# Two-layer transformer with dual attention mixer, dense FFN and routed experts

A Trainium2 kernel in Tile, and a series of changes to it. Each change is traced through the code, then its result is given.

The kernel carries 256 tokens of width 1024 through two layers; the first ends in a dense feed-forward block and the second in eight routed experts. The large weights arrive by nc.sync DMAs into raw tiles, and, except in rest, split turns each into a float32r high part on ScalarE and a remainder on VectorE, so that TensorE sums several products per block in PSUM. In moe, each job streams one expert's up and down blocks; end then splits the down result, spreads it over token rows with the back matrices and adds it, scaled by gates, to acc. The generators chain and merge set the order in which the jobs' code is written: places 0, 2, 3 and 4 in a row, then place 1 interleaved with 5, 6 and 7. Tile orders the accesses through dependencies and per-tag slots; experts_ps uses mm=4, tp=1 and aux=3, which is all eight banks given by the Trainium skill's page "PSUM — Partial Sum Buffer".

## The inputs

The reference program's inputs, by name, type and shape:

~~~text
x: float32 [1, 256, 1024]
ln_in_g: float32 [1024]
ln_in_b: float32 [1024]
w_in: float32 [2, 1024, 5128]
b_fgate: float32 [2, 8]
lam_q1: float32 [2, 64]
lam_k1: float32 [2, 64]
lam_q2: float32 [2, 64]
lam_k2: float32 [2, 64]
subln_g: float32 [2, 128]
w_branch_fox: float32 [2, 512, 1024]
w_branch_diff: float32 [2, 512, 1024]
w_out: float32 [2, 1024, 1024]
ln_mix_g: float32 [2, 1024]
ln_mix_b: float32 [2, 1024]
rel_bias: float32 [32, 4]
w_ffn_gate_up: float32 [1, 1024, 5632]
w_ffn_down: float32 [1, 2816, 1024]
w_router: float32 [1, 1024, 8]
w_expert_gate_up: float32 [1, 8, 1024, 7168]
w_expert_down: float32 [1, 8, 3584, 1024]
ln_ffn_g: float32 [2, 1024]
ln_ffn_b: float32 [2, 1024]
~~~

## The kernel

This version passes the check below. Parts that the changes do not touch are left out, as marked.

~~~python
import math
from contextlib import ExitStack
import numpy as np
import concourse.bass as bass
from concourse import mybir
F32 = mybir.dt.float32
F32R = mybir.dt.float32r
BF = mybir.dt.bfloat16
I32 = mybir.dt.int32
AF = mybir.ActivationFunctionType
OP = mybir.AluOpType
AX = mybir.AxisListType.X
D = 1024
S = 256
DEPTH = 2
KT = D // 128
FOX = 512
D_FF = 2816
FK = D_FF // 128
NE = 8
FE = 3584
ALPHA = (2.0 * DEPTH) ** 0.25
EPS = 1e-5
BIG = -1e30
C_FQ, C_FK, C_FV, C_FG = 0, 512, 1024, 1536
C_DQ, C_DK, C_DV, C_GA, C_GB = 1544, 2056, 2568, 3080, 4104
PW = 2048
# ... lines 28 to 48 left out
class Body:
    def __init__(self, ctx, tc, a):
        self.tc, self.nc, self.a = tc, tc.nc, a
        self.const = ctx.enter_context(tc.tile_pool(name="const", bufs=1))
        self.wp = ctx.enter_context(tc.tile_pool(name="wp", bufs=3))
        self.keep = ctx.enter_context(tc.tile_pool(name="keep", bufs=2))
        self.dram = ctx.enter_context(tc.tile_pool(name="scr", bufs=1, space=bass.MemoryType.DRAM))
        self.nraw, self.nw = 4, 3
        self.extra, self.turn = None, 0
    def bank(self, tag, bufs):
        return self.ps.tile([128, 512], F32, name=tag, tag=tag, bufs=bufs)
    def side(self, ctx, name):
        return ctx.enter_context(self.tc.tile_pool(name=name, bufs=1, side="right", reuse_waits="tile"))
    def banks(self, ctx, name, **banks):
        self.nb = banks
        self.ps = ctx.enter_context(self.tc.tile_pool(name=name, bufs=1, space=bass.MemoryType.PSUM, reuse_waits="tile"))
    def mm_bank(self):
        return self.bank("mm", self.nb["mm"])
    def tp_bank(self):
        return self.bank("tp", self.nb["tp"])
    def aux_bank(self):
        return self.bank("aux", self.nb["aux"])
    def o_bank(self):
        return self.bank("o", self.nb["o"])
    def mm(self, out, lhsT, rhs, start, stop):
        self.nc.tensor.matmul(out, lhsT, rhs, start=start, stop=stop)
    def gran(self, name, dt=F32):
        return self.wk.tile([128, 1024], dt, name=name, tag="g", bufs=self.ng)
    def hgran(self, name, dt=F32):
        return self.keep.tile([128, 1024], dt, name=name, tag="hT", bufs=4)
    def hrow(self, name, dt=F32):
        return self.keep.tile([128, D], dt, name=name, tag="h", bufs=4)
    def raw(self):
        pool, n = self.wp, self.nraw
        if self.extra:
            self.turn = (self.turn + 1) % (self.nraw + self.extra[1])
            if self.turn >= self.nraw:
                pool, n = self.extra
        return pool.tile([128, PW], F32, name="raw", tag="raw", bufs=n)
    def piece(self, src, behind=False):
        nc = self.nc
        A, B = src.shape[1], src.shape[2]
        n = A * B
        raw = self.raw()
        nc.sync.dma_start(raw[:, :n].rearrange("p (a b) -> p a b", b=B), src)
        hi = self.wp.tile([128, PW], F32R, name="whi", tag="whi", bufs=self.nw)
        lo = self.wp.tile([128, PW], F32R, name="wlo", tag="wlo", bufs=self.nw)
        with ExitStack() as ctx:
            if behind:
                for ins in self.hold:
                    ctx.enter_context(self.tc.issue_after(ins.ins))
            self.split(hi[:, :n], lo[:, :n], raw[:, :n])
        return (hi[:, :n].rearrange("p (a b) -> p a b", b=B),
                lo[:, :n].rearrange("p (a b) -> p a b", b=B))
    def tok(self, out, xT, k0, w, t, c0, c1, first, last):
        wh, wl = w
        n = wh.shape[1]
        xh, xl = xT
        for i in range(n):
            h = xh(k0 + i, t)
            self.mm(out, h, wh[:, i, c0:c1], first and i == 0, False)
            self.mm(out, h, wl[:, i, c0:c1], False, False)
            self.mm(out, xl(k0 + i, t), wh[:, i, c0:c1], False, last and i == n - 1)
    def feat(self, out, xT, k0, w, c0):
        wh, wl = w
        n = wh.shape[1]
        xh, xl = xT
        for i in range(n):
            h = xh(k0 + i, None)
            self.mm(out, wl[:, i, c0:c0 + 128], h, i == 0, False)
            self.mm(out, wh[:, i, c0:c0 + 128], h, False, False)
            self.mm(out, wh[:, i, c0:c0 + 128], xl(k0 + i, None), False, i == n - 1)
    def split(self, hi, lo, src):
        return (self.nc.scalar.activation(hi, src, AF.Copy),
                self.nc.vector.tensor_sub(lo, src, hi.bitcast(F32)))
    def wide(self, name, gran):
        t = {}
# ... lines 126 to 128 left out
        def get(part):
            def f(kt, tt):
                g = t[part, kt // 4]
                c = (kt % 4) * 256
                if tt is None:
                    return g[:, c:c + 256]
                return g[:, c + tt * 128:c + tt * 128 + 128]
            return f
        return t, (get("h"), get("l"))
    def put_T(self, parts, src, tt):
        b = self.tp_bank()
        for i in range(4):
            self.nc.tensor.transpose(b[:, i * 128:(i + 1) * 128], src[:, i * 128:(i + 1) * 128], self.ident)
        cut = [p.rearrange("p (k s) -> p k s", s=256)[:, :, tt * 128:(tt + 1) * 128] for p in parts]
        return self.split(cut[0], cut[1], b.rearrange("p (k s) -> p k s", s=128))
    def rsqrt(self, v, n):
        nc = self.nc
        y, q, m = (self.keep.tile([128, 4], F32, name=f"rs_{i}", bufs=4)[:, :n] for i in "yqm")
        nc.vector.tensor_scalar(y.bitcast(I32), v.bitcast(I32), -0.5, float(0x5F3759DF), op0=OP.mult, op1=OP.add)
        nc.vector.tensor_scalar(m, v, -0.5, None, op0=OP.mult)
        for _ in range(3):
            if n == 1:
                nc.vector.scalar_tensor_tensor(q, y, m, y, op0=OP.mult, op1=OP.mult)
            else:
                nc.vector.tensor_mul(q, y, y)
                nc.vector.tensor_mul(q, q, m)
            nc.vector.scalar_tensor_tensor(y, q, 1.5, y, op0=OP.add, op1=OP.mult)
        return y
    def gb_load(self, g, b, tag):
        nc = self.nc
        out = []
        for ap in (g, b):
            halves = []
            for hf in range(2):
                x = self.wk.tile([128, 512], F32, name="ln_gb", tag=tag[0], bufs=tag[1])
                nc.sync.dma_start(x, bass.AP(tensor=ap.tensor, offset=ap.offset + hf * 512, ap=[[0, 128], [1, 512]]))
                halves.append(x)
            out.append(halves)
        return out
    def ln_tile(self):
        return self.keep.tile([128, 2, 6], F32, name="ln_st", bufs=4)
    def ln_stats(self, r, st, hf):
        self.nc.vector.bn_stats(out=st[:, hf], in_=r[:, hf * 512:(hf + 1) * 512])
    def ln_apply(self, r, st, gb, then):
        nc = self.nc
        mv = self.keep.tile([128, 2], F32, name="ln_mv")
        nc.vector.bn_aggr(out=mv, in_=st)
        ve = self.keep.tile([128, 1], F32, name="ln_ve")
# ... lines 177 to 184 left out
    def setup(self):
        nc, a, c = self.nc, self.a, self.const
        pool = nc.gpsimd
        def pattern(name, shape, dt, base_val, cmp, fill, base, step, mult, tag=None):
            if tag:
                x = self.wk.tile([128, 512], dt, name=name, tag=tag, bufs=2)[:, :shape[1]]
            else:
                x = c.tile(shape, dt, name=name)
            pool.memset(x, base_val)
            pool.affine_select(out=x, in_=x, compare_op=cmp, fill=fill, base=base,
                               pattern=[[step, shape[1]]], channel_multiplier=mult)
            return x
# ... lines 197 to 201 left out
        self.identb = c.tile([128, 128], BF, name="identb")
        nc.vector.tensor_copy(self.identb, self.ident)
        self.fold = c.tile([128, 64], F32, name="fold")
        nc.vector.tensor_add(self.fold, self.ident[:, 0:64], self.ident[:, 64:128])
        self.antir = c.tile([128, 128], F32R, name="antir")
        nc.vector.tensor_copy(self.antir, anti)
        self.maskb = c.tile([128, 128], BF, name="maskb")
        nc.vector.tensor_copy(self.maskb, mask)
        self.belowb = c.tile([128, 128], BF, name="belowb")
        nc.vector.tensor_copy(self.belowb, below)
        self.onesb = c.tile([128, 128], BF, name="onesb")
        pool.memset(self.onesb, 1.0)
        self.iota = c.tile([128, 128], F32, name="iota")
        pool.iota(self.iota, pattern=[[1, 128]], base=0, channel_multiplier=0,
                  allow_small_or_imprecise_dtypes=True)
        self.iota2 = c.tile([128, 128], F32, name="iota2")
        pool.iota(self.iota2, pattern=[[0, 2], [1, 64]], base=0, channel_multiplier=0,
                  allow_small_or_imprecise_dtypes=True)
        self.tri8 = c.tile([128, 8, 8], F32, name="tri8")
# ... lines 221 to 224 left out
        for t in range(2):
            x = c.tile([128, 128], F32, name=f"lx{t}")
            pool.memset(x, 0.0)
            self.lx.append(x)
        self.rows = c.tile([128, 30], F32, name="rows")
        nc.gpsimd.dma_start(self.rows, a["c_rows"])
    def setup_bias(self):
        nc, a, c = self.nc, self.a, self.const
        rel = self.at.tile([32, 4], F32, name="rel", bufs=1)
        nc.gpsimd.dma_start(rel, a["rel_bias"])
        hot = self.wk.tile([128, 512], F32, name="hot", tag="p", bufs=2)
        nc.gpsimd.dma_start(hot[:32, :384], a["c_band"][0:32])
        far = self.wk.tile([128, 512], F32, name="far", tag="p", bufs=2)
# ... lines 238 to 240 left out
        band = self.at.tile([128, 512], F32, name="band", tag="pT", bufs=2)
        nc.vector.tensor_add(band[:4, :384], b[:4, :384], far[:4, :384])
        scr = self.dram.tile([4, 384], F32, name="scr")
# ... lines 244 to 247 left out
        hi = self.at.tile([128, 4, 256], F32R, name="bias_h", bufs=1)
        lo = self.at.tile([128, 4, 256], F32R, name="bias_l", bufs=1)
        self.split(hi.rearrange("p h k -> p (h k)"), lo.rearrange("p h k -> p (h k)"), full)
        self.bias = (hi, lo)
    def mixer_small(self, l):
        nc, a = self.nc, self.a
        def bc(ap, n, name):
            x = self.at.tile([128, n], F32, name=name, bufs=1)
            nc.gpsimd.dma_start(x, bass.AP(tensor=ap.tensor, offset=ap.offset, ap=[[0, 128], [1, n]]))
            return x
# ... lines 258 to 261 left out
        s2 = self.at.tile([128, 2], F32, name="lam_s", bufs=1)
# ... lines 263 to 266 left out
        neg = self.at.tile([128, 1], F32, name="lam_n", bufs=1)
# ... lines 268 to 270 left out
    def forget(self, x):
        nc = self.nc
        def tmp(i):
            return self.at.tile([128, 2, 8], F32, name=f"fg{i}", bufs=1)
# ... lines 275 to 291 left out
        ch = self.wk.tile([128, 512], F32R, name="cum_h", tag="p2", bufs=2)[:, :256]
        cl = self.wk.tile([128, 512], F32, name="cum_l", tag="p2", bufs=2)[:, :256]
        self.split(ch, cl, cum[:, :256])
        r = self.rows
        L = self.at.tile([128, 256], F32R, name="cum_L", bufs=1)
        R = self.at.tile([128, 256], F32, name="cum_R", bufs=1)
# ... lines 298 to 302 left out
        RA = []
# ... lines 304 to 309 left out
    def softmax(self, b, n, w, tag):
        nc = self.nc
        b3 = b.rearrange("p (n w) -> p n w", w=w)
        m = self.at.tile([128, 4], F32, name="sm_m", bufs=4)
        nc.vector.tensor_reduce(m[:, :n], b3, axis=AX, op=OP.max, negate=True)
        p = self.wk.tile([128, 512], F32, name="p", tag=tag, bufs=2)
        s = self.at.tile([128, 4], F32, name="sm_s", bufs=4)
        for i in range(n):
            nc.scalar.activation(p[:, i * w:(i + 1) * w], b3[:, i], AF.Exp, bias=m[:, i:i + 1],
                                 accum_out=s[:, i:i + 1])
        return p, s
    def blocks_T(self, p):
        b = self.tp_bank()
        for i in range(4):
            self.nc.tensor.transpose(b[:, i * 128:(i + 1) * 128], p[:, i * 128:(i + 1) * 128], self.ident)
        pT = self.at.tile([128, 512], F32, name="pT", tag="pT", bufs=2)
        self.nc.scalar.activation(pT, b, AF.Copy)
        return pT
    def mixer(self, l, xT):
# ... lines 329 to 340 left out
        fg = self.at.tile([128, 2, 8], F32, name="fg", bufs=1)
        for t in range(2):
            v["f", t] = self.at.tile([128, 512], F32, name="fv", tag="v", bufs=4)
# ... lines 344 to 346 left out
        qk = {}
        def proj(nm, c0, scale):
            qk[nm] = self.gran(nm)
            for i in range(2):
                wpc = self.piece(w[:, :, c0 + 256 * i:c0 + 256 * i + 256])
                b = self.mm_bank()
                for j in range(2):
                    self.feat(b[:, j * 256:(j + 1) * 256], xT, 0, wpc, j * 128)
                nc.scalar.activation(qk[nm][:, i * 512:(i + 1) * 512], b, AF.Copy, scale=scale)
                yield
            qk[nm] = qk[nm].rearrange("p (j s) -> p j s", s=256)
        def values():
            dps = {}
            for i in range(2):
                wpc = self.piece(w[:, 4 * i:4 * i + 4, C_DV:C_DV + 512])
                for t in range(2):
                    if i == 0:
                        dps[t] = self.mm_bank()
                    self.tok(dps[t], xT, 4 * i, wpc, t, 0, 512, i == 0, i == 1)
                yield
            for t in range(2):
                v["d", t] = self.at.tile([128, 512], F32, name="dv", tag="v", bufs=4)
                nc.scalar.activation(v["d", t], dps[t], AF.Copy)
        def beside(main, side, skip):
            for n, _ in enumerate(main):
                if n >= skip:
                    next(side, None)
            for _ in side:
                pass
# ... lines 376 to 378 left out
        L, RA = self.forget(fg)
        yts = {}
        def y_tile():
            return self.at.tile([128, 512], F32, name="y", tag="y", bufs=2)
        def y_T(half):
            if half not in yts:
                yts[half] = [self.gran("yT", F32R) for _ in range(2)]
            return yts[half]
        def fox():
            for t in range(2):
                o = self.o_bank()
                si = self.at.tile([128, 8], F32, name="fsum", bufs=2)
# ... lines 391 to 420 left out
        def diff():
            for t in range(2):
                o = self.o_bank()
                kw = 128 * (t + 1)
                for g, n in ([(0, 4)] if t == 0 else [(0, 2), (2, 2)]):
                    pp = []
                    for c in range(2):
# ... lines 428 to 435 left out
                        r = self.at.tile([128, 4], F32, name="sm_r", bufs=4)
# ... lines 437 to 456 left out
                ss = self.at.tile([128, 4], F32, name="ss", bufs=2)
# ... lines 458 to 469 left out
        def gating(i):
            for nm, c0 in (("a", C_GA), ("b", C_GB)):
                wpc = self.piece(w[:, :, c0 + 256 * i:c0 + 256 * i + 256])
                b = self.mm_bank()
                for j in range(2):
                    self.feat(b[:, j * 256:(j + 1) * 256], xT, 0, wpc, j * 128)
                nc.scalar.activation(gate[nm, i // 2][:, (i % 2) * 512:(i % 2) * 512 + 512], b, AF.Tanh, scale=0.5)
                yield
# ... lines 478 to 485 left out
        for i in range(2):
            wpc = [self.piece(wb[j][:, :, 512 * i:512 * i + 512]) for j in range(2)]
            for jp in range(2):
                parts = []
                for br in range(2):
# ... lines 491 to 493 left out
                    m = self.wk.tile([128, 512], F32, name="mrg", tag=("p", "p2")[br], bufs=2)
# ... lines 495 to 513 left out
        def load(i, hf):
            k0, n = cuts[i]
            pcs[i, hf] = self.piece(w[:, k0:k0 + n, hf * 512:hf * 512 + 512])
        def go(i, hf, t):
            if i == 0:
                ps[t, hf] = self.aux_bank() if hf else self.mm_bank()
            last = i == len(cuts) - 1
            self.tok(ps[t, hf], xT, cuts[i][0], pcs[i, hf], t, 0, 512, i == 0, last)
            if last:
                cs = slice(hf * 512, hf * 512 + 512)
                self.nc.vector.scalar_tensor_tensor(r[t][:, cs], h[t][:, cs], ALPHA, ps[t, hf], op0=OP.mult, op1=OP.add)
                self.ln_stats(r[t], st[t], hf)
        def norm(t):
            if t == 0:
                out.extend(self.wide("hT", self.hgran))
            return self.ln_apply(r[t], st[t], gb,
                                 lambda hf: self.put_T([out[0][p, hf] for p in "hl"], r[t][:, hf * 512:(hf + 1) * 512], t))
# ... lines 531 to 544 left out
    def ffn(self, xT):
# ... lines 546 to 548 left out
        for i in range(11):
# ... lines 550 to 555 left out
            if i == 0:
                pcs = [self.piece(w[:, :, c0:c0 + 256], c0 > 0) for c0 in (0, D_FF)]
                for t in range(2):
# ... lines 559 to 561 left out
                    s = self.wk.tile([128, 512], F32, name="silu", tag="p", bufs=2)
# ... lines 563 to 577 left out
            s = self.wk.tile([128, 512], F32, name="silu", tag="p", bufs=2)
# ... lines 579 to 582 left out
        def get(part):
            def f(kt, t):
                c = (kt % 4) * 256 + t * 128
                return hg[part, kt // 4][:, c:c + 128]
            return f
        return get("h"), get("l")
    def route(self, xT, h):
        nc, a = self.nc, self.a
        V = nc.vector
        def small(name, shape, dt=F32):
            return self.wk.tile(shape, dt, name=name, bufs=1)
# ... lines 594 to 604 left out
        hot = [self.wk.tile([128, 9, 128], F32, name=f"hot{t}", bufs=1) for t in range(2)]
        x0 = [self.mm_bank() for _ in range(2)]
        for t in range(2):
# ... lines 608 to 615 left out
            lgT = self.wk.tile([8, 128], F32, name="lgT", bufs=2)
# ... lines 617 to 620 left out
            eq = self.wk.tile([128, 64], F32, name="rk_eq", bufs=2)
            gt = self.wk.tile([128, 64], F32, name="rk_gt", bufs=2)
# ... lines 623 to 628 left out
            rank = self.wk.tile([128, 8], F32, name="rank", bufs=2)
# ... lines 630 to 639 left out
            for kt in range(KT):
                self.mm(x0[kt // 4][:, (kt % 4) * 128:(kt % 4) * 128 + 128], h[t][:, kt * 128:(kt + 1) * 128],
                        hot[t][:, 0], t == 0 and kt % 4 == 0, t == 1 and kt % 4 == 3)
        x = [self.hgran("x" + p, F32R) for p in "hl"]
        for q in range(2):
            self.split(x[0][:, q * 512:q * 512 + 512], x[1][:, q * 512:q * 512 + 512], x0[q])
        yield hot, [lambda kt, _, g=g: g[:, kt * 128:(kt + 1) * 128] for g in x]
        pb = self.aux_bank()
        self.mm(pb[:, 0:8], self.onesb, selb[:, 0:8], True, False)
        self.mm(pb[:, 0:8], self.onesb, selb[:, 8:16], False, True)
        V.tensor_copy(cnt, pb[:, 0:8])
        m = small("rt_m", [128, 2])
        V.tensor_reduce(m, lg, axis=AX, op=OP.max, negate=True)
        comb = small("comb", [128, 2, 8])
        for t in range(2):
# ... lines 655 to 663 left out
        V.tensor_tensor(cmp, key[:, None, :].to_broadcast([128, 8, 8]),
                        key[:, :, None].to_broadcast([128, 8, 8]), op=OP.is_gt)
        place = small("place", [128, 8])
        V.tensor_reduce(place, cmp, axis=AX, op=OP.add)
        at = small("at", [128, 8, 8])
        V.tensor_tensor(at, self.iota[:, 0:8, None].to_broadcast([128, 8, 8]),
                        place[:, None, :].to_broadcast([128, 8, 8]), op=OP.is_equal)
        def by_place(name, src):
            x = small("bp_t", [128, 8, 8])
            V.tensor_tensor(x, at, src[:, None, :].to_broadcast([128, 8, 8]), op=OP.mult)
            y = small(name, [128, 8])
            V.tensor_reduce(y, x, axis=AX, op=OP.add)
            return y
# ... lines 677 to 691 left out
        for t in range(2):
# ... lines 693 to 697 left out
            V.tensor_scalar(hot[t][:, 8], self.iota2, far[:, t:t + 1], None, op0=OP.is_equal)
        yield eidi, pos, gates, overi, mxi
    def gather(self, h, hot, idx, packed):
        w = 64 if packed else 128
        if packed:
            x = self.hgran("xp", F32R).rearrange("p (k s) -> p k s", s=128)
        else:
            x = [self.hgran("x" + p, F32R) for p in "hl"]
        for q in range(2):
# ... lines 707 to 712 left out
            if packed:
                ks = slice(4 * q, 4 * q + 4)
                self.split(x[:, ks, 0:64], x[:, ks, 64:128], bk[:, :256].rearrange("p (k s) -> p k s", s=64))
            else:
                cs = slice(q * 512, q * 512 + 512)
                self.split(x[0][:, cs], x[1][:, cs], bk)
        if packed:
            return lambda kt: x[:, kt]
        return [lambda kt, _, g=g: g[:, kt * 128:(kt + 1) * 128] for g in x]
    def tile_mm(self, out, packed, x, k0, w, c0, first, last):
        if not packed:
            return self.tok(out, x, k0, w, 0, c0, c0 + 512, first, last)
        n = w[0].shape[1]
        for i in range(n):
            for j, part in enumerate(w):
                self.mm(out, x(k0 + i), part[:, i, c0:c0 + 512], first and i + j == 0, last and i == n - 1 and j == 1)
    def hidden(self, bks, packed, slots):
        nc = self.nc
        pool, tag, n_buf = slots
        if not packed:
            s = self.wk.tile([128, 512], F32, name="silu", tag="silu", bufs=4)
# ... lines 734 to 738 left out
            h = [pool.tile([128, 512], F32R, name="eh", tag=tag, bufs=n_buf) for _ in range(2)]
            self.split(h[0], h[1], tb)
            return h
        tb = self.tp_bank()
        for n, bk in enumerate(bks):
            s = self.wk.tile([128, 512], F32, name="rows", tag="silu", bufs=4)
            nc.scalar.activation(s, bk, AF.Copy)
            for i in range(4):
                self.mm(tb[:, 256 * n + i * 64:256 * n + (i + 1) * 64], s[:, i * 128:(i + 1) * 128], self.fold, True, True)
        s = self.wk.tile([128, 512], F32, name="silu", tag="silu", bufs=4)[:, :256]
        nc.scalar.activation(s, tb[:, :256], AF.Silu)
        nc.vector.tensor_mul(s, s, tb[:, 256:512])
        h = pool.tile([128, 512], F32R, name="eh", tag=tag, bufs=n_buf).rearrange("p (k s) -> p k s", s=128)
        self.split(h[:, :, 0:64], h[:, :, 64:128], s.rearrange("p (k s) -> p k s", s=64))
        return h
    def job(self, wg, wd, tiles, gates, place, hot, acc, banks):
        nc = self.nc
        hid = [[] for _ in tiles]
        dn = {}
        backs = []
        up_bank, dn_bank, out_bank = banks
        def up(c):
            bks = [[] for _ in tiles]
            for j, c0 in enumerate((512 * c, FE + 512 * c)):
                for i in range(2):
                    wpc = self.piece(wg(i, c0))
                    for n, (packed, x, _, _) in enumerate(tiles):
                        if i == 0:
                            bks[n].append(up_bank())
                        self.tile_mm(bks[n][-1], packed, x(), 4 * i, wpc, 0, i == 0, i == 1)
                    if i + j == 2:
                        for n, (packed, _, _, slots) in enumerate(tiles):
                            hid[n].append(self.hidden(bks[n], packed, slots))
                    yield 1
        def down(hf, i):
            wpc = self.piece(wd(hf, i))
            for n, (packed, _, _, _) in enumerate(tiles):
                hs = hid[n]
                if packed:
                    x = lambda kt: hs[kt // 4][:, kt % 4]
                else:
                    x = [lambda kt, _, p=p: hs[kt // 4][p][:, (kt % 4) * 128:(kt % 4) * 128 + 128] for p in range(2)]
                if i == 0:
                    dn[hf, n] = dn_bank()
                self.tile_mm(dn[hf, n], packed, x, 4 * i, wpc, 0, i == 0, i == 6)
            yield 1
        def end(hf):
            ys = []
            for n in range(len(tiles)):
                y = [self.wk.tile([128, 512], F32R, name="y", tag="y", bufs=self.ny) for _ in range(2)]
                self.split(y[0], y[1], dn[hf, n])
                ys.append(y)
            last = 2 * len(tiles) - 1
            cs = slice(hf * 512, hf * 512 + 512)
            for t in range(2):
                bk = out_bank()
                k = 0
                for n in range(len(tiles)):
                    for part in ys[n]:
                        self.mm(bk, backs[n][:, t * 128:(t + 1) * 128], part, k == 0, k == last)
                        k += 1
                nc.vector.scalar_tensor_tensor(acc[t][:, cs], bk, gates()[t][:, place:place + 1], acc[t][:, cs],
                                               op0=OP.mult, op1=OP.add)
        def ups():
            for c in range(7):
                yield from up(c)
        def back():
            for n, (packed, _, idx, _) in enumerate(tiles):
                tb = self.tp_bank()
                for t in range(2):
                    nc.tensor.transpose(tb[:, t * 128:(t + 1) * 128], hot[t][:, idx], self.ident)
                x = self.wk.tile([128, 256], F32R, name="back", tag="back", bufs=3)
                nc.scalar.activation(x, tb[:, :256], AF.Copy)
                backs.append(x)
        def downs():
            for hf in range(2):
                for i in range(7):
                    yield from down(hf, i)
                    if hf == 0 and i == 2:
                        back()
                    if hf == 1 and i == 1:
                        end(0)
        return ups(), downs(), lambda: end(1)
    def moe(self, ctx, h, xT, g, b):
        nc, a, tc = self.nc, self.a, self.tc
        wg = a["w_expert_gate_up"][0]
        wd = a["w_expert_down"][0]
        def weights(e):
            if isinstance(e, int):
                sg, sd = wg[e], wd[e]
                sg = sg.rearrange("(k p) n -> p k n", p=128)
                sd = sd.rearrange("(k p) n -> p k n", p=128)
            else:
                sg = wg[bass.ds(e, 1)].rearrange("o (k p) n -> p (o k) n", p=128)
                sd = wd[bass.ds(e, 1)].rearrange("o (k p) n -> p (o k) n", p=128)
            return (lambda i, c0: sg[:, 4 * i:4 * i + 4, c0:c0 + 512]), (lambda hf, i: sd[:, 4 * i:4 * i + 4, hf * 512:hf * 512 + 512])
        def lazy(idx, packed, *slots):
            box = []
            def get():
                if not box:
                    box.append(self.gather(h, hot, idx, packed))
                return box[0]
            return packed, get, idx, slots
        self.banks(ctx, "experts_ps", mm=4, tp=1, aux=3)
        eh = self.wk, "eh", self.neh
        routing = self.route(xT, h)
        hot, x0 = next(routing)
        acc = []
        for t in range(2):
            y = self.hrow(f"acc{t}")
            nc.vector.tensor_scalar(y, h[t], ALPHA, None, op0=OP.mult)
            acc.append(y)
        got = {}
        eid = {0: NE - 1}
        tiles = {0: [(False, lambda: x0, 0, eh)]}
        for place in (2, 3, 4):
            tiles[place] = [lazy(place, False, *eh)]
        def chain(places, banks):
            end = None
            for k, place in enumerate(places):
                if place:
                    eid[place] = nc.sync.value_load(got["eidi"][0:1, place:place + 1], min_val=0, max_val=NE - 1)
                up, down, next_end = self.job(*weights(eid[place]), tiles[place], lambda: got["gates"], place, hot, acc, banks)
                for n, z in enumerate(up):
                    if n == 1 and end:
                        end()
                    yield z
                for n, z in enumerate(down):
                    if n == 4 and k + 1 < len(places):
                        tiles[places[k + 1]][0][1]()
                    yield z
                end = next_end
            yield end
        def run(steps, n=None):
            for z in steps:
                if callable(z):
                    return z
                if n is not None:
                    n -= 1
                    if n == 0:
                        return
        def merge(x, y, nx, ny, lead):
            i = j = 0
            while i < nx or j < ny:
                if i < nx and i * (ny - lead) <= j * nx:
                    i += 1
                    yield next(x)
                else:
                    j += 1
                    yield next(y)
        one = chain((0, 2, 3, 4), (self.mm_bank, self.aux_bank, self.mm_bank))
        run(one, 4)
        eidi, pos, gates, overi, mxi = next(routing)
        got["gates"], got["eidi"] = gates, eidi
        run(one, 4 * 42 - 4 - 6)
        self.later.close()
        self.extra = None
        slots = self.side(self.later, "group")
        tiles[1] = [lazy(1, False, *eh), lazy(8, True, slots, "far", 7)]
        for place in (5, 6, 7):
            tiles[place] = [lazy(place, True, slots, "near", 7)]
        for place in (1, 5):
            for x in tiles[place]:
                x[1]()
        last = run(one)
        big = chain((1,), (self.mm_bank,) * 3)
        small = chain((5, 6, 7), (self.aux_bank,) * 3)
        for n, z in enumerate(merge(big, small, 43, 127, 8)):
            if n == 1:
                last()
            if callable(z):
                z()
        self.overflow(h, hot, pos, gates, overi, mxi, weights, eid, acc)
        gb = self.gb_load(g, b, ("eh", self.neh))
        for t in range(2):
            st = self.ln_tile()
            for hf in range(2):
                self.ln_stats(acc[t], st, hf)
            def store(hf):
                cs = slice(hf * 512, hf * 512 + 512)
                nc.sync.dma_start(a["out"][t * 128:(t + 1) * 128, cs], acc[t][:, cs])
            self.ln_apply(acc[t], st, gb, store)
    def overflow(self, h, hots, pos, gates, overi, mxi, weights, eid, acc):
        nc, tc = self.nc, self.tc
        n = nc.values_load(mxi[0:1, 0:1], min_val=-S, max_val=S)
        with tc.If(n > 0):
            for place, base in ((0, 128), (1, 192), (2, 128), (3, 128), (5, 64), (6, 64), (7, 64)):
                more = nc.values_load(overi[0:1, place:place + 1], min_val=-S, max_val=S)
                with tc.If(more > 0):
                    self.rest(h, pos, gates, weights(NE - 1 if place == 0 else eid[place]), place, base, acc)
    def rest(self, h, pos, gates, w, place, base, acc):
        nc = self.nc
        wg, wd = w
        col = self.wk.tile([128, 2], F32, name="o_col", bufs=1)
        hot = []
        hb = self.tp_bank()
        for t in range(2):
            nc.vector.tensor_scalar(col[:, t:t + 1], pos[t][:, place:place + 1], -float(base), None, op0=OP.add)
            x = self.wk.tile([128, 512], F32, name="o_hot", tag="eh", bufs=self.neh)
            nc.vector.tensor_scalar(x[:, :128], self.iota, col[:, t:t + 1], None, op0=OP.is_equal)
            nc.tensor.transpose(hb[:, t * 128:(t + 1) * 128], x[:, :128], self.ident)
            hot.append(x)
        back = self.wk.tile([128, 256], F32, name="o_back", tag="back", bufs=3)
        nc.vector.tensor_copy(back, hb[:, :256])
# ... lines 943 to 952 left out
        for c in range(7):
            bks = []
            for c0 in (512 * c, FE + 512 * c):
                bk = self.mm_bank()
                for i in range(2):
                    raw = self.raw()
                    w3 = raw[:, :2048].rearrange("p (a b) -> p a b", b=512)
                    nc.sync.dma_start(w3, wg(i, c0))
                    for k in range(4):
                        kt = 4 * i + k
                        self.mm(bk, xT[:, kt * 128:(kt + 1) * 128], w3[:, k], kt == 0, kt == KT - 1)
                bks.append(bk)
            s = self.wk.tile([128, 512], F32, name="silu", tag="silu", bufs=4)
            nc.scalar.activation(s, bks[0], AF.Silu)
# ... lines 967 to 970 left out
            x = self.wk.tile([128, 512], F32, name="o_h", tag="eh", bufs=self.neh)
            nc.scalar.activation(x, tb, AF.Copy)
            hT.append(x)
        for hf in range(2):
            dn = self.aux_bank()
            for i in range(7):
                raw = self.raw()
                w3 = raw[:, :2048].rearrange("p (a b) -> p a b", b=512)
                nc.sync.dma_start(w3, wd(hf, i))
                for k in range(4):
                    self.mm(dn, hT[i][:, k * 128:(k + 1) * 128], w3[:, k], i + k == 0, i == 6 and k == 3)
            cs = slice(hf * 512, hf * 512 + 512)
            y = self.wk.tile([128, 512], F32, name="o_y", tag="eh", bufs=self.neh)
            nc.scalar.activation(y, dn, AF.Copy)
            for t in range(2):
                bk = self.mm_bank()
                self.mm(bk, back[:, t * 128:(t + 1) * 128], y, True, True)
                nc.vector.scalar_tensor_tensor(acc[t][:, cs], bk, gates[t][:, place:place + 1], acc[t][:, cs],
                                               op0=OP.mult, op1=OP.add)
    def run(self, stop=None):
        with ExitStack() as early, ExitStack() as extra:
            with ExitStack() as ctx:
                self.ng = 11
                self.wk = ctx.enter_context(self.tc.tile_pool(name="dense", bufs=2))
                self.banks(ctx, "dense_ps", mm=3, tp=2, aux=2, o=1)
                self.at = self.side(early, "att")
                self.early, self.later = early, extra
                h, hT = self.dense(stop)
            if stop is not None:
                return h
            with ExitStack() as ctx:
                self.neh, self.ny = 14, 4
                self.wk = ctx.enter_context(self.tc.tile_pool(name="experts", bufs=2, reuse_waits="tile"))
                self.moe(ctx, h, hT, self.a["ln_ffn_g"][1], self.a["ln_ffn_b"][1])
    def dense(self, stop):
        nc, a = self.nc, self.a
        x = a["x"][0]
        xs = []
        for t in range(2):
            r = self.hrow("h")
            nc.sync.dma_start(r, x[t * 128:(t + 1) * 128, :])
            xs.append(r)
            if t == 0:
                gb = self.gb_load(a["ln_in_g"], a["ln_in_b"], ("gb", 4))
        self.setup()
        h = []
        tt, hT = self.wide("hT", self.hgran)
        for t in range(2):
            st = self.ln_tile()
            for hf in range(2):
                self.ln_stats(xs[t], st, hf)
            last = self.ln_apply(xs[t], st, gb, lambda hf: self.put_T([tt[p, hf] for p in "hl"], xs[t][:, hf * 512:(hf + 1) * 512], t))
            h.append(xs[t])
            if t == 0:
                self.hold = last
        self.setup_bias()
        for l in range(DEPTH):
            mT, wo = self.mixer(l, hT)
            h, hT = self.out_norm(h, mT, wo, KT, a["ln_mix_g"][l], a["ln_mix_b"][l])
            if stop == ("mix", l):
                return h, hT
            if l == 0:
                fT = self.ffn(hT)
                wd = a["w_ffn_down"][0].rearrange("(k p) n -> p k n", p=128)
                h, hT = self.out_norm(h, fT, wd, FK, a["ln_ffn_g"][l], a["ln_ffn_b"][l])
                if stop == ("ffn", l):
                    return h, hT
        return h, hT
_INS = ["x", "ln_in_g", "ln_in_b", "w_in", "b_fgate", "lam_q1", "lam_k1", "lam_q2", "lam_k2", "subln_g",
# ... lines 1040 to 1042 left out
def kernel(**inputs):
    import concourse.bacc as _bacc
    import concourse.tile as _tile
    from concourse.bass_utils import run_bass_kernel_spmd as _run
    nc = _bacc.Bacc("TRN2", target_bir_lowering=False, num_devices=1)
    arrays, aps = {}, {}
    band, rows = constants()
    for name, arr in [(n, np.ascontiguousarray(inputs[n])) for n in _INS] + [("c_band", band), ("c_rows", rows)]:
        arrays["in_" + name] = arr
        aps[name] = nc.dram_tensor("in_" + name, arr.shape, mybir.dt.from_np(arr.dtype), kind="ExternalInput").ap()
    aps["out"] = nc.dram_tensor("out", (S, D), F32, kind="ExternalOutput").ap()
    with _tile.TileContext(nc, schedule_with_timeline_sim=True) as tc:
        with ExitStack() as ctx:
            Body(ctx, tc, aps).run()
# ... lines 1057 to 1059 left out
~~~

## The check

Each version is built for the chip and then run in the instruction-level simulator with its race detector on. The run must end, and the outputs must be finite and agree with the reference within bounds. A version can fail by a data race (a PSUM bank conflict among them), a semaphore race, a deadlock, NaN or inf, wrong values, a read of memory that it has not written, or a refusal by the build. The simulator fills memory that was never written with NaN and refuses most reads of bytes that still belong to an earlier tile. Tile gives a tile its slot at its first write; tiles of one tag take their slots in the order in which the code first writes them, while other ready work may be reordered; a deadlock over slots is found when the kernel is built.

## Change 1, to the kernel above

~~~diff
--- before.py
+++ after.py
@@ -85,19 +85,30 @@
             if self.turn >= self.nraw:
                 pool, n = self.extra
         return pool.tile([128, PW], F32, name="raw", tag="raw", bufs=n)
-    def piece(self, src, behind=False):
+    def piece(self, src, behind=False, slots=None):
         nc = self.nc
         A, B = src.shape[1], src.shape[2]
         n = A * B
-        raw = self.raw()
-        nc.sync.dma_start(raw[:, :n].rearrange("p (a b) -> p a b", b=B), src)
+        if slots:
+            pool, tag, bufs = slots
+            raws = []
+            for i in range(A):
+                raws.append(pool.tile([128, B], F32, name="raw", tag=tag, bufs=bufs))
+                nc.sync.dma_start(raws[-1], src[:, i])
+        else:
+            raw = self.raw()
+            nc.sync.dma_start(raw[:, :n].rearrange("p (a b) -> p a b", b=B), src)
         hi = self.wp.tile([128, PW], F32R, name="whi", tag="whi", bufs=self.nw)
         lo = self.wp.tile([128, PW], F32R, name="wlo", tag="wlo", bufs=self.nw)
         with ExitStack() as ctx:
             if behind:
                 for ins in self.hold:
                     ctx.enter_context(self.tc.issue_after(ins.ins))
-            self.split(hi[:, :n], lo[:, :n], raw[:, :n])
+            if slots:
+                for i in range(A):
+                    self.split(hi[:, i * B:(i + 1) * B], lo[:, i * B:(i + 1) * B], raws[i])
+            else:
+                self.split(hi[:, :n], lo[:, :n], raw[:, :n])
         return (hi[:, :n].rearrange("p (a b) -> p a b", b=B),
                 lo[:, :n].rearrange("p (a b) -> p a b", b=B))
     def tok(self, out, xT, k0, w, t, c0, c1, first, last):
@@ -757,11 +768,12 @@
         dn = {}
         backs = []
         up_bank, dn_bank, out_bank = banks
+        eh = self.wk, "eh", self.neh
         def up(c):
             bks = [[] for _ in tiles]
             for j, c0 in enumerate((512 * c, FE + 512 * c)):
                 for i in range(2):
-                    wpc = self.piece(wg(i, c0))
+                    wpc = self.piece(wg(i, c0), slots=eh if place == 0 and 4 * c + 2 * j + i in (7, 8, 9) else None)
                     for n, (packed, x, _, _) in enumerate(tiles):
                         if i == 0:
                             bks[n].append(up_bank())
~~~

The change lets piece load a weight block as separate 512-column tiles from a given tag, and job uses the eh tag for three up pieces of place 0. Two things are to be checked: whether every eh slot lent to a staging tile is freed before the hidden tiles of that job need it, and whether the per-tile splits fill all the whi and wlo columns that tok reads.

For an unpacked tile `hidden` writes two eh tiles per c, and place 0 has one such tile, so its seven c values need 14 slots; `self.neh` is 14. The condition picks the last block of c = 1 and the first two of c = 2, each with A = 4. Up to block 8 the tag sees 2 hidden, 4 staging, 2 hidden and 4 staging tiles, 12 in all. Block 9 brings the count to 16, so two of its tiles wait for block 7's staging. That staging is read only by its own splits, which need a whi and a wlo slot, freed by matmuls of earlier blocks. No release depends on a later eh tile, and the remaining ten hidden tiles find 14 - 4 = 10 slots.

`wg(i, c0)` has shape [128, 4, 512], so B is 512 and n is 2048, equal to `PW`. Each DMA fills one whole tile from `src[:, i]`, and the splits write columns `i * B:(i + 1) * B` for i = 0 to 3. `tok` reads `wh[:, i, c0:c1]` over exactly those ranges, all written.

Verdict: it passes the check.

Result: the version passed the check.

## Change 2, to the kernel above

This one passes the check and is taken as given; a later change starts from it.

~~~diff
--- before.py
+++ after.py
@@ -70,6 +70,8 @@
         return self.bank("aux", self.nb["aux"])
     def o_bank(self):
         return self.bank("o", self.nb["o"])
+    def sm_bank(self):
+        return self.bank("sm", self.nb["sm"])
     def mm(self, out, lhsT, rhs, start, stop):
         self.nc.tensor.matmul(out, lhsT, rhs, start=start, stop=stop)
     def gran(self, name, dt=F32):
~~~

## Change 3, to the kernel above

~~~diff
--- before.py
+++ after.py
@@ -999,7 +999,7 @@
             if stop is not None:
                 return h
             with ExitStack() as ctx:
-                self.neh, self.ny = 14, 4
+                self.neh, self.ny = 14, 3
                 self.wk = ctx.enter_context(self.tc.tile_pool(name="experts", bufs=2, reuse_waits="tile"))
                 self.moe(ctx, h, hT, self.a["ln_ffn_g"][1], self.a["ln_ffn_b"][1])
     def dense(self, stop):
~~~

The change lowers self.ny, the slot count of the y tag in the experts pool, from four to three. Two things are to be checked: whether the y tiles that end must hold together for place 1, whose job has two tiles, fit in self.ny slots, and whether the end calls of the merged chains big and small can each obtain y slots in the order written.

In `end` the first loop builds `ys` for every tile before any matmul is written. Place 1 has two tiles, index 1 and index 8, and each takes a high and a low y, so four y tiles precede the matmuls. Both passes over t read all four, so none can be released before the t = 1 matmuls. The tag has three slots.

Places 0, 2, 3 to 7 have one tile each and need two y tiles per `end`, which fits. Place 1's chain `big` takes its up, down and output banks from `mm`, four in number. Its `end(0)` comes after `down(1, 1)`, when `dn[1, 0]` and `dn[1, 1]` are open sums. The first split frees `dn[0, 0]`, and the t = 0 output takes that bank. `dn[0, 1]` is still held, because its `tensor_sub` has to read it.

That `tensor_sub` writes the fourth y and waits for a y slot. The three held y tiles wait for the t = 1 matmuls. Those need a fifth mm bank, and `dn[0, 1]` is released only by the same `tensor_sub`. The circle is closed.

Verdict: it deadlocks.

Result: the version deadlocked.

~~~text
DeadlockException: Deadlock detected!
Tile y_13048 (needed by I-13050, InstTensorTensor from kernel.py::123) is waiting for a slot of tag 'y' (without tag= or offset=, a tile's tag is its name) of pool 'experts' (bufs=3); all of that tag's slots are held by y_13043, y_13044, y_13047.
Tile mm_13057 (needed by I-13058, InstMatmult from kernel.py::74) is waiting for a slot of tag 'mm' (without tag= or offset=, a tile's tag is its name) of pool 'experts_ps' (bufs=4); all of that tag's slots are held by mm_12345, mm_12889, mm_12902, mm_13051.
If the tiles on a line above must be live at the same time, raise bufs= for their tag or give some of them another tag.
  line 1054, in kernel: with _tile.TileContext(nc, schedule_with_timeline_sim=True) as tc:
~~~

## Change 4, on top of change 2

~~~diff
--- before.py
+++ after.py
@@ -898,7 +898,7 @@
         slots = self.side(self.later, "group")
         tiles[1] = [lazy(1, False, *eh), lazy(8, True, slots, "far", 7)]
         for place in (5, 6, 7):
-            tiles[place] = [lazy(place, True, slots, "near", 7)]
+            tiles[place] = [lazy(place, True, slots, "near", 8)]
         for place in (1, 5):
             for x in tiles[place]:
                 x[1]()
@@ -1001,7 +1001,7 @@
             if stop is not None:
                 return h
             with ExitStack() as ctx:
-                self.neh, self.ny = 14, 4
+                self.neh, self.ny = 14, 3
                 self.wk = ctx.enter_context(self.tc.tile_pool(name="experts", bufs=2, reuse_waits="tile"))
                 self.moe(ctx, h, hT, self.a["ln_ffn_g"][1], self.a["ln_ffn_b"][1])
     def dense(self, stop):
~~~

The change raises the near tag of the group pool from seven slots to eight and lowers self.ny from four to three. Two things are to be checked: whether all y tiles that end writes before its matmuls can release any of them fit in self.ny slots, and whether the group pool with eight near slots fits in SBUF beside the experts pool.

The y tiles of one `end` are all written in its first loop, two per entry of `tiles`, and the matmuls for t = 0 and t = 1 each read every one of them. `tiles[1]` has two entries, so place 1 needs four live y tiles against `self.ny` = 3.

A near tile and a y tile are both [128, 512] of four bytes, 2 KiB per partition. The group pool gains one and the experts pool loses one, so together they occupy what they did in the version it starts from. Space is no obstacle.

The y tag is. At place 1's `end(0)`, the high and low y of the first tile and the high y of the second hold all three slots. The second tile's `tensor_sub` waits for a fourth, which keeps `dn[0, 1]` held. The four mm banks are then `dn[0, 1]`, `dn[1, 0]`, `dn[1, 1]` and the t = 0 output. The t = 1 output needs another, freed only by that `tensor_sub`, while the y slots are freed only by the t = 1 matmuls. Neither can start.

Verdict: it deadlocks.

Result: the version deadlocked.

~~~text
DeadlockException: Deadlock detected!
Tile y_13048 (needed by I-13050, InstTensorTensor from kernel.py::125) is waiting for a slot of tag 'y' (without tag= or offset=, a tile's tag is its name) of pool 'experts' (bufs=3); all of that tag's slots are held by y_13043, y_13044, y_13047.
Tile mm_13057 (needed by I-13058, InstMatmult from kernel.py::76) is waiting for a slot of tag 'mm' (without tag= or offset=, a tile's tag is its name) of pool 'experts_ps' (bufs=4); all of that tag's slots are held by mm_12345, mm_12889, mm_12902, mm_13051.
If the tiles on a line above must be live at the same time, raise bufs= for their tag or give some of them another tag.
  line 1056, in kernel: with _tile.TileContext(nc, schedule_with_timeline_sim=True) as tc:
~~~
